# A change to a kernel

A Trainium2 kernel in raw Bass. Each change is traced through the code before it is run; then its result is given, and at the end why.

## The inputs

From the reference program:

~~~python
D_MODEL = 1024
BATCH = 1
SEQ = 256
DEPTH = 2
HEAD_DIM = 64
NSA_HEADS = 8
NSA_GROUPS = 2
NSA_HPG = NSA_HEADS // NSA_GROUPS
CMP_LEN = 32
CMP_STRIDE = 16
CMP_HIDDEN = 256
SEL_BLK = 64
N_SEL = 16
WINDOW = 512
DSA_HEADS = 8
DSA_KV_RANK = 128
IDX_HEADS = 8
IDX_DIM = 64
DSA_TOPK = 256
DIFF_HEADS = 8
DIFF_DIM = 64
D_FF = 4 * D_MODEL
NUM_BUCKETS = 32
MAX_DISTANCE = 128
REL_HEADS = NSA_HEADS + DSA_HEADS
QBLK = 128
N_EVEN = (DEPTH + 1) // 2
N_ODD = DEPTH // 2
ALPHA = (2 * DEPTH) ** 0.25
BETA = (8 * DEPTH) ** -0.25
NEG_INF = -1e30
BIG = 1e9
EPS = 1e-5
NSA_Q = NSA_HEADS * HEAD_DIM
NSA_KV = 2 * NSA_GROUPS * HEAD_DIM
NSA_GATE = NSA_HEADS * 3
DSA_Q = DSA_HEADS * HEAD_DIM
EVEN_SIZES = (NSA_Q, NSA_KV, NSA_KV, NSA_KV, NSA_GATE, DSA_Q, DSA_KV_RANK, IDX_HEADS * IDX_DIM, IDX_DIM, IDX_HEADS)
EVEN_IN = sum(EVEN_SIZES)
EVEN_OUT = NSA_Q + DSA_HEADS * HEAD_DIM
ODD_IN = 3 * DIFF_HEADS * 2 * DIFF_DIM
ODD_OUT = DIFF_HEADS * 2 * DIFF_DIM
DEPTH_2 = 1
CONV_W = 5
def setup_inputs(seed=0):
    out = dict(first_inputs(seed))
    for name, value in second_inputs(seed + 1).items():
        if name != "x":
            out[name + "_2"] = value
    return out
def setup_inputs(seed=0):
    import zlib
    import numpy as np
    out = dict(_drawn_inputs(seed))
    spreads = {}
    factors = {'nsa_pe_k': 19.988,
     'dsa_kv_norm': 8.0,
     'diff_subln': 8.0,
     'dn_out_norm_2': 11.687,
     'q_norm_2': 27.356,
     'k_norm_2': 27.284,
     'norm_mix_post_2': 3.6,
     'norm_mlp_pre_2': 13.642,
     'norm_mlp_post_2': 51.804}
    for name, (base, spread) in spreads.items():
        noise = np.random.default_rng([zlib.crc32(name.encode()), seed]).standard_normal(out[name].shape)
        drawn = base * np.exp(spread * noise) if base else spread * noise
        out[name] = __import__('jax').numpy.asarray(drawn.astype(out[name].dtype))
    for name, factor in factors.items():
        out[name] = (out[name] * factor).astype(out[name].dtype)
    return out
~~~

## The kernel

This version passes the check below. Parts that the changes do not touch are left out, as marked.

~~~python
import math
from contextlib import ExitStack
from functools import partial
import numpy as np
import concourse.bass as bass
from concourse import mybir
F32 = mybir.dt.float32
F32R = mybir.dt.float32r
ALU = mybir.AluOpType
ACT = mybir.ActivationFunctionType
AX_X = mybir.AxisListType.X
ROOTS = "natural_log_exp_and_others"
P = 128
D = 1024
KT = D // P
# ... lines 16 to 31 left out
HALF = 64
# ... lines 33 to 36 left out
CW = SLOT // KT
# ... lines 38 to 57 left out
    at = np.where(dist >= 0, t5_bucket(dist), NUM_BUCKETS)
    return np.ascontiguousarray(rows[at].transpose(0, 2, 1))
def square_masks():
# ... lines 61 to 63 left out
    j = i // HALF * HALF + np.arange(HALF)[None, :]
# ... lines 65 to 79 left out
COLUMNS = (("ident", P), ("c", KT), ("ada_b", 96), ("ln_g", 4 * KT), ("ln_b", 4 * KT), ("mix_pre", KT),
           ("mlp_pre", KT), ("subln", 1), ("dn_norm", 1), ("pe_k", 16), ("pe_v", 16), ("conv", 60))
COL_AT = {}
for _name, _n in COLUMNS:
    COL_AT[_name] = (sum(n for _, n in COLUMNS[:len(COL_AT)]), _n)
N_COLS = sum(n for _, n in COLUMNS)
# ... lines 86 to 92 left out
class Signal:
# ... lines 94 to 99 left out
    def stage(self, name):
        if name not in self.sems:
            self.sems[name] = self.ctx.enter_context(self.nc.semaphore(f"{self.engine}_{name}"))
# ... lines 103 to 113 left out
    def at(self, *name):
        return self.told.get(name, (None, 1)) if self.counting else self.told[name]
# ... lines 116 to 127 left out
    def at(self, name, times=1):
        return self.sems.get(name), 16 * times
# ... lines 130 to 136 left out
    def take(self, e, name, signal, *told, hold=False):
        i = self.free.pop(0)
        if self.emptied[i] is not None:
            of, what = self.emptied[i]
            e.wait_ge(*of.at(*what))
        self.emptied[i] = (signal, told)
        self.by_name[name] = i
        if not hold:
            self.free.append(i)
        return self.t[i]
# ... lines 147 to 158 left out
        self.at, self.top = 0, 0
    def take(self, name, *shape, rows=P, dtype=F32, at=None):
        n = int(np.prod(shape))
        if at is None:
            at, self.at = self.at, self.at + -(-n // 8) * 8
        assert self.base + 4 * (at + n) <= self.end, (name, at, n, (self.end - self.base) // 4)
        self.top = max(self.top, at + n)
        t = self.nc.alloc_sbuf_tensor_at(name, [P, n], dtype, offset=self.base + 4 * at)
        a = t[0:rows, :]
        if len(shape) == 2:
            return a.rearrange("p (a b) -> p a b", a=shape[0])
        if len(shape) == 3:
            return a.rearrange("p (a b c) -> p a b c", a=shape[0], b=shape[1])
        return a
# ... lines 173 to 181 left out
    for step in range(N_UP + LAG):
# ... lines 183 to 200 left out
WIDTH = {"nsa_w2_k": HALF, "nsa_w2_v": HALF, "nsa_w1_k": 256, "nsa_w1_v": 256}
def piece_shape(piece):
    name, _, kind, *at_n = piece
    return (P, KT, sum(at_n[1::2])) if kind == "cols" else (P, at_n[1], WIDTH.get(name, D))
def raw_name(key):
    return "raw_" + (key if isinstance(key, str) else "_".join(str(k) for k in key))
# ... lines 207 to 213 left out
        at, n = at_n
        w = w[:, at * n:at * n + n, :]
    return np.ascontiguousarray(w).reshape(P, -1)
def program(nc, I, out):
    ctx = ExitStack()
    with ctx:
        mem = Memory(nc)
        pe, act, vec, pool = (Signal(nc, ctx, n) for n in ("tensor", "scalar", "vector", "gpsimd"))
        landed = Landed(nc, ctx)
        ps = Banks(nc, ctx)
# ... lines 224 to 228 left out
        c_act = mem.take("c_act", KT)
        c_exp = mem.take("c_exp", KT)
# ... lines 231 to 236 left out
        n_hl = KT * L2 + KT * SEQ
# ... lines 238 to 253 left out
        hH, hL = x_split = halves(0, KT, SEQ)
        oH, oL = halves(KT * L2, KT, SEQ)
        uH, uL = oH, oL
        spare_at = mem.at
        n_tok = mem.take("n_tok", QT, D)
        y_tmp = mem.take("y_tmp", QT, D)
        hT = mem.take("hT", KT, SEQ)
# ... lines 261 to 264 left out
        ada_cols = mem.take("ada_cols", 4, KT)
        mod_cols = mem.take("mod_cols", 2, KT)
# ... lines 267 to 275 left out
        raw = mem.take("raw", 4, SEQ)
# ... lines 277 to 283 left out
        ckvT = mem.take("ckvT", SEQ)
        iw = mem.take("iw", QT, 8)
        kvn_row = mem.take("kvn_row", P, at=relu_at + 864)
        top8 = mem.take("top8", QT, 8)
        gel = mem.take("gel", 2, 2, 30)
        kcT = mem.take("kcT", 2, NCMP)
        v_cmp = mem.take("v_cmp", 2, HALF)
        pc = mem.take("pc", QT * 8, 32)
        w_uv = mem.take("w_uv", 512)
        pcT = mem.take("pcT", 2, SEQ)
        ukT = mem.take("ukT", 4, P)
        NB = 4
        zb = mem.take("zb", NB, UC, at=spare_at)
        pT = mem.take("pT", NB, UC, at=spare_at + NB * UC)
        sq = mem.take("sq", QT, P, at=spare_at + 2 * NB * UC)
        bc = mem.take("bc", QT * 8, NCMP, at=spare_at + 2 * NB * UC + 256)
        blk = mem.take("blk", 2, 16, 32, at=spare_at)
        hid = mem.take("hid", 2, 120, at=spare_at + 1024)
        hid_part = mem.take("hid_part", 2, SEQ, at=spare_at + 1264)
        fold = mem.take("fold", 30, at=spare_at + 1776)
        c_wide = mem.take("c_wide", KT, 32, at=spare_at + 1808)
        w2 = mem.take("w2", 2, 2, HALF, at=spare_at + 3568)
        ik_tok = mem.take("ik_tok", QT, HALF, at=spare_at + 3824)
        isc = mem.take("isc", UC, at=ln_at)
        taken = mem.take("taken", UC, at=ln_at + UC)
        relu = mem.take("relu", 2, UC, at=ln_at + 2 * UC)
        olat = mem.take("olat", 2, SEQ, at=ln_at + 4 * UC)
        cst = mem.take("cst", 4, QT * 8, at=relu_at)
        ust = mem.take("ust", NB, 8, at=relu_at + 64)
        dbias = mem.take("dbias", 2, UC, at=relu_at + 96)
        highs.append(mem.take("high2", SLOT, dtype=F32R, at=phase_base + 4640))
        lows.append(mem.take("low2", SLOT, dtype=F32R, at=phase_base + 4640 + SLOT))
        late_at = phase_base + 160
        LATE = 9
        all_masks = mem.take("masks", 6 * P + (2 * JOIN + 1) * HALF, at=late_at)
        masks = all_masks[:, 0:6 * P].rearrange("p (a b) -> p a b", a=6)
        half_masks = all_masks[:, 6 * P:].rearrange("p (a b) -> p a b", a=2 * JOIN + 1)
        after = late_at + (6 + 2 * LEVELS) * P
        a_log_row, dtb_row = mem.take("a_log_row", 8, at=after), mem.take("dtb_row", 8, at=after + 8)
        qk_norm_row = mem.take("qk_norm_row", 2, 64, at=after + 16)
        rope = mem.take("rope", 3, 64, at=after + 144)
        meta_x = mem.take("meta_x", D, rows=META, at=after + 336)
# ... lines 326 to 339 left out
        ada = lambda l, j: [("ada", l, j, 0), ("ada", l, j, 1)]
        raw_ = lambda *name: [("raw", name if len(name) > 1 else name[0])]
# ... lines 342 to 348 left out
        LOADS = [
            *ada(0, 0), *ada(0, 2), *ada(0, 1), *ada(0, 3), *raw_("kv"), *w(0, 1, 2), *ada(0, 4), ("ada", 0, 5, 0),
            *raw_("cmp", 0, 0), *raw_("cmp", 0, 1), *raw_("cmp", 1, 0), ("ada", 0, 5, 1), *raw_("cmp", 1, 1), ("ada", 0, 6, 0),
            *w(3), *raw_("ksv"), *raw_("vwg"), *w(4), ("ada", 0, 6, 1), ("ada", 0, 7, 0), *w(5), ("ada", 0, 7, 1), *w(6),
            ("ada", 0, 8, 0), *w(7), ("ada", 0, 8, 1), *w(8), *ada(0, 9), *w(9, 10, 11),
            *mlp_loads(MLP0, {2 + 2 * i: a for i, a in enumerate(
                [ada(0, 10), ada(0, 11), *[ada(1, j) for j in range(10)]])}),
            *w(*range(OD, MLP1)),
            *mlp_loads(MLP1, {2: ada(1, 10), 4: ada(1, 11)}),
            *w(IN2, IN2 + 1, IN2 + 2), *raw_("ba"), *w(*range(IN2 + 3, OUT2 + 4)), *w(*range(MLP2, MLP2 + 2 * N_UP))]
        o_lands = [mem.take(f"o_land{i}", KT, SEQ, at=split_at[i] + KT * L2) for i in range(2)]
        LANDS = {"o_high": o_lands[0], "o_low": o_lands[1], "x_tok": x_tok, "hT": hT}
        LAND_OF = ("o_high", "o_low", "x_tok", "o_high", "o_low", "x_tok", "o_high", "o_low", "x_tok", "hT")
        BY_SELF = {("ada", 0, 4 + i // 2, i % 2): (name, LAND_OF[:i].count(name) + 1) for i, name in enumerate(LAND_OF)}
        LAND_BEFORE = {item: [o for o in BY_SELF if BY_SELF[o] == (name, nth - 1)] for item, (name, nth) in BY_SELF.items()}
        LOAD_AT = {item: k for k, item in enumerate(LOADS)}
        RING = [item for item in LOADS if item not in BY_SELF]
        RING_AT = {item: k for k, item in enumerate(RING)}
        def item_shape(item):
            if item[0] == "ada":
                return (P, 4, 512)
            return piece_shape(WEIGHTS[item[1]] if item[0] == "w" else RAW[item[1]])
        def source(item):
            if item[0] == "ada":
                return I["ada_halves"][item[1], item[2], item[3]]
            if item[0] == "raw":
                return I[raw_name(item[1])][:, :]
            return I["chunks"][item[1], :, 0:int(np.prod(item_shape(item)[1:]))]
        def in_ring(item):
            if item in BY_SELF:
                t = LANDS[BY_SELF[item][0]].rearrange("p a b -> p (a b)")
                return shaped(t, item_shape(item))
            return shaped(ring[RING_AT[item] % SLOTS], item_shape(item))
        def ring_part(item):
            if item in BY_SELF:
                return in_ring(item).rearrange("p a b -> p (a b)")
            return ring[RING_AT[item] % SLOTS][:, 0:int(np.prod(item_shape(item)[1:]))]
        def ring_landed(item):
            if item in BY_SELF:
                return landed.at("by_" + BY_SELF[item][0], BY_SELF[item][1])
            k = RING_AT[item]
            return landed.at(f"ring{k % SLOTS}", k // SLOTS + 1)
        def low_made(c):
            return vec.at("low", c)
# ... lines 393 to 399 stand in the diff
            e.wait_ge(*ring_landed(("w", c)))
            if BEFORE[c] >= 0:
                e.wait_ge(*pe.at("used", BEFORE[c]))
            e.activation(weights(c)[0], in_ring(("w", c)), ACT.Copy).then_inc(*act.up("high", c))
        def lower_weights(e, c):
            high, low = weights(c)
            e.wait_ge(*act.at("high", c))
            e.tensor_tensor(low, in_ring(("w", c)), high.bitcast(F32), ALU.subtract).then_inc(*vec.up("low", c))
        def split_mm(e, out_, a, b, start, stop):
            (ah, al), (bh, bl) = a, b
            e.matmul(out_, ah, bh, start=start, stop=False)
            e.matmul(out_, ah, bl, start=False, stop=False)
            return e.matmul(out_, al, bh, start=False, stop=stop)
        def feature_product3(e, w, c0, src, toks, out_):
            for k in range(KT):
                last = split_mm(e, out_, (w[0][:, k, c0:c0 + P], w[1][:, k, c0:c0 + P]),
                                (src[0][:, k, toks], src[1][:, k, toks]), k == 0, k == KT - 1)
            return last
        def token_product3(e, w, n_cols, src, toks, out_):
            for k in range(KT):
                last = split_mm(e, out_, (src[0][:, k, toks], src[1][:, k, toks]),
                                (w[0][:, k, 0:n_cols], w[1][:, k, 0:n_cols]), k == 0, k == KT - 1)
# ... lines 422 to 430 left out
                last = e.matmul(out_, src[:, k, toks], w[:, k, c0:c0 + n_cols], start=k == 0, stop=k == n - 1)
            return last
        def rsqrt(e, dst, src, scale, eps, *told):
            n = src.shape[0]
            e.activation(dst, src, ACT.Ln, bias=eps[0:n, 0:1], scale=scale).then_inc(*act.up())
            e.wait_ge(*act.now())
            e.activation(dst, dst, ACT.Exp, scale=-0.5).then_inc(*act.up(*told))
        def keep_running(e, n, *name):
            if n:
                b = ps.take(e, ("idle", *name), pe, "idle", *name)
                for _ in range(n):
                    m = e.matmul(b[:, 0:P], ident, ident, start=True, stop=True)
                m.then_inc(*pe.up("idle", *name))
        def idle_products(e, b, n):
            for _ in range(n):
                e.matmul(b[:, 0:P], ident, ident, start=True, stop=True)
# ... lines 447 to 452 stand in the diff
            for k in range(4):
                m = e.matmul(b[32 * k:32 * k + 32, :], c_wide[:, 4 * kc + k, :], w_[:, k, :], start=kc == 0, stop=kc == 1)
            m.then_inc(*pe.up("ada", 0, j, kc))
        def ada_parts(e, j):
            n = ADA_N[0, j]
            e.wait_ge(*pe.at("ada", 0, j, 1))
            if n >= 2:
                e.wait_ge(*pe.at("ada_sum", n - 2))
            e.activation(ada_acc[:, n % 2, :], ps.of(("parts", j))[:, :], ACT.Copy).then_inc(*act.up("ada", 0, j, 1))
        def ada_op(e, l, j, i):
            n, kc, k = ADA_N[l, j], i // 4, i % 4
            acc, w_ = ada_acc[:, n % 2, :], in_ring(("ada", l, j, kc))
            c_ = c_act[:, i:i + 1]
            if k == 0:
                e.wait_ge(*ring_landed(("ada", l, j, kc)))
            if i == 0:
                e.wait_ge(*pe.at("ada_sum", n - 2))
                e.tensor_scalar(acc, w_[:, k, :], c_, None, ALU.mult).then_inc(*vec.up("ada_op", l, j, i))
            else:
                e.wait_ge(*vec.at("ada_op", l, j, i - 1))
                e.scalar_tensor_tensor(acc, w_[:, k, :], c_, acc, ALU.mult, ALU.add).then_inc(*vec.up("ada_op", l, j, i))
            if k == 3:
                vec.also("ada", l, j, kc)
        def ada_half(e, l, j, kc):
            for k in range(4):
                ada_op(e, l, j, 4 * kc + k)
        def ada_sum(e, l, j):
# ... lines 480 to 486 stand in the diff
                for i in range(4):
                    m = e.matmul(b[:, i:i + 1], acc[:, i * P:(i + 1) * P], ones[:, 0:1], start=True, stop=True)
            m.then_inc(*pe.up("ada_sum", n))
        def ada_put(e, l, j):
            n, part, half = ADA_N[l, j], j // 2, j % 2
            b = ps.of(("ada", n))
            e.wait_ge(*pe.at("ada_sum", n))
            if part in (2, 5):
                rows = gate_rows[:, part // 3, half_cols(half)]
                e.wait_ge(*landed.at(f"gate{part // 3}", l + 1))
                e.scalar_tensor_tensor(rows, b[:, :], 1.0, rows, ALU.add, ALU.add).then_inc(*vec.up("ada_put", n))
            else:
                which = {0: 0, 1: 1, 3: 2, 4: 3}[part]
                e.tensor_tensor(ada_cols[:, which, half * 4:half * 4 + 4], b[:, 0:4], col("ada_b", l * 48 + j * 4, 4),
                                ALU.add).then_inc(*vec.up("ada_put", n))
        def gate_load(e, l, g):
# ... lines 503 to 507 left out
        def modulation(e, sub, ln, *told):
# ... lines 509 to 515 left out
            e.tensor_tensor(mod_cols[:, 1, :], mod_cols[:, 0, :], col("ln_b", ln * KT, KT), ALU.mult).then_inc(*vec.up())
# ... lines 517 to 519 left out
            e.tensor_tensor(mod_cols[:, 0, :], mod_cols[:, 0, :], col("ln_g", ln * KT, KT), ALU.mult).then_inc(*vec.up(*told))
        HALVES = (slice(0, HALF), slice(HALF, P))
# ... lines 522 to 528 left out
        def compress_tensor(e, kv):
            b = ps.take(e, ("hidden", kv), act, "hid_part", kv)
            for lc in range(2):
                w_ = in_ring(("raw", ("cmp", kv, lc)))
                e.wait_ge(*ring_landed(("raw", ("cmp", kv, lc))))
# ... lines 534 to 539 left out
                m.then_inc(*pe.up("raw", ("cmp", kv, lc)))
# ... lines 541 to 549 left out
        def ev_tensor(e):
            e.wait_ge(*landed.at("cols"))
            e.wait_ge(*vec.at("ones"))
            e.wait_ge(*vec.at("c_wide"))
            for n, j in enumerate((0, 2, 1, 3)):
                ps.take(e, ("parts", j), act, "ada", 0, j, 1)
                for kc in range(2):
                    ada_products(e, j, kc)
                keep_running(e, 8 if n < 3 else 3, "parts", j)
                ada_sum(e, 0, j)
# ... lines 560 to 562 left out
            w_ = in_ring(("raw", "kv"))
            e.wait_ge(*ring_landed(("raw", "kv")))
            for i in range(2):
# ... lines 566 to 568 left out
                for t in range(QT):
                    for k in range(4 * i, 4 * i + 4):
                        m = e.matmul(ps.of(("kv", t))[:, 0:P + 8 + HALF], hT[:, k, tok(t)], w_[:, k, :], start=k == 0, stop=k == KT - 1)
            m.then_inc(*pe.up("raw", "kv"))
            for i in range(2):
                e.wait_ge(*vec.at("h", i))
            project(e, 0, "raw")
# ... lines 576 to 583 left out
            for t in range(QT):
                m = e.transpose(b[0:HALF, tok(t)], ik_tok[:, t, :], ident)
            m.then_inc(*pe.up("ik"))
            project(e, 2, "iq1")
            ada_sum(e, 0, 4)
# ... lines 589 to 599 left out
            ada_sum(e, 0, 5)
            w_ = in_ring(("raw", "ksv"))
            b = ps.take(e, "ks", act, "ks")
            e.wait_ge(*ring_landed(("raw", "ksv")))
# ... lines 604 to 607 left out
            m.then_inc(*pe.up("raw", "ksv"))
            project(e, 3, "kw", 1)
            w_ = in_ring(("raw", "vwg"))
            b = ps.take(e, "vwg", act, "gates_in")
            e.wait_ge(*ring_landed(("raw", "vwg")))
            for t in range(QT):
                m = token_product(e, w_, 0, P + 24, hT, tok(t), b[:, t * 160:t * 160 + P + 24])
            m.then_inc(*pe.up("raw", "vwg"))
            project(e, 4, "q0")
            ada_sum(e, 0, 6)
            b = ps.take(e, "kc", act, "kc")
            e.wait_ge(*landed.at("w2", 2))
            e.wait_ge(*vec.at("gelu"))
            for i in range(2):
                m = e.matmul(b[0:HALF, 0:30], w2[:, 0, i, :], gel[:, 0, i, :], start=i == 0, stop=i == 1)
            m.then_inc(*pe.up("raw", "w2k"))
            b = ps.take(e, "vc", act, "vc")
            for g in range(2):
                for i in range(2):
                    m = e.matmul(b[0:NCMP, HALVES[g]], gel[:, 1, i, g * NCMP:(g + 1) * NCMP], w2[:, 1, i, :],
                                 start=i == 0, stop=i == 1)
            m.then_inc(*pe.up("raw", "w2v"))
            project(e, 5, "q1")
            e.wait_ge(*act.at("q1", 1))
            e.wait_ge(*act.at("kc"))
# ... lines 633 to 659 left out
        def ev_scalar(e):
# ... lines 661 to 663 left out
            for i, (js, mine) in enumerate((((0, 2), range(0, 4)), ((1, 3), range(4, 6)))):
                for j in js:
                    ada_parts(e, j)
# ... lines 667 to 678 left out
            e.wait_ge(*pe.at("raw", "kv"))
# ... lines 680 to 687 left out
            for t in range(QT):
                e.activation(ik_tok[:, t, :], ps.of(("kv", t))[:, P + 8:P + 8 + HALF], ACT.Copy).then_inc(
                    *(act.up("ik_tok") if t else act.up()))
            for i in range(2):
                e.wait_ge(*pe.at("product", "raw", i))
                for g in range(2):
                    s_ = ps.of(("raw", i))[HALVES[g], :]
                    e.activation(raw[0:HALF, 2 * i + g, :], s_[:, 0:SEQ], ACT.Copy).then_inc(*act.up())
                    c = e.activation(raw[HALF:P, 2 * i + g, 0:SEQ - 1], s_[:, 1:SEQ], ACT.Copy)
                    c.then_inc(*(act.up("raw", i) if g else act.up()))
# ... lines 698 to 702 left out
            e.activation(ikT[0:HALF, :], ps.of("ik")[0:HALF, 0:SEQ], ACT.Copy).then_inc(*act.up())
            e.activation(ikT[HALF:P, :], ps.of("ik")[0:HALF, 0:SEQ], ACT.Copy).then_inc(*act.up("ik"))
            pair_copy(e, iqT, "iq1", 2)
            for kv in range(2):
                e.wait_ge(*pe.at("raw", ("cmp", kv, 1)))
# ... lines 708 to 720 left out
            e.wait_ge(*pe.at("raw", "ksv"))
# ... lines 722 to 727 left out
            e.wait_ge(*pe.at("raw", "vwg"))
# ... lines 729 to 736 left out
            e.wait_ge(*pe.at("raw", "w2k"))
            for half in range(2):
                c = e.activation(kcT[HALVES[half], :, :], ps.of("kc")[0:HALF, 0:30].rearrange("p (g n) -> p g n", g=2),
                                 ACT.Copy)
                c.then_inc(*(act.up("kc") if half else act.up()))
            e.wait_ge(*pe.at("raw", "w2v"))
            for base in range(0, P, 32):
                c = e.activation(v_cmp[base:base + NCMP, :, :],
                                 ps.of("vc")[0:NCMP, 0:2 * HALF].rearrange("p (g n) -> p g n", g=2), ACT.Copy)
# ... lines 746 to 761 left out
        def ev_vector(e):
# ... lines 763 to 767 left out
            e.tensor_scalar(c_exp, col("c", 0, KT), -EXP_MAX, None, ALU.max).then_inc(*vec.up("c_exp"))
# ... lines 769 to 773 left out
            e.tensor_tensor(c_act, col("c", 0, KT), c_exp, ALU.mult).then_inc(*vec.up())
            e.memset(c_wide, 0.0).then_inc(*vec.up())
            e.wait_ge(*vec.now())
            e.tensor_copy(c_wide[:, :, 0], c_act).then_inc(*vec.up("c_wide"))
            e.memset(blk, 0.0).then_inc(*vec.up("blk_zero"))
            for i in range(2):
                half = slice(4 * i, 4 * i + 4)
                ada_put(e, 0, i)
                ada_put(e, 0, 2 + i)
# ... lines 783 to 802 left out
            e.wait_ge(*act.at("raw", 1))
            e.wait_ge(*vec.at("blk_zero"))
            for kv in range(2):
                pe_ = col("pe_v" if kv else "pe_k", 0, 16)
                for g in range(2):
                    even = raw[:, 2 * kv + g, :].rearrange("p (n l j) -> p l n j", l=8, j=2)[:, :, :, 0]
# ... lines 809 to 816 left out
            ada_put(e, 0, 4)
# ... lines 818 to 830 left out
            ada_put(e, 0, 5)
# ... lines 832 to 841 left out
            ada_put(e, 0, 6)
# ... lines 843 to 951 left out
        def head_out_scalar(e, i, name, stage):
            e.wait_ge(*pe.at(*name))
            if stage == "nsa" and i == 0:
                e.wait_ge(*vec.at("ada", 0, 7, 1))
# ... lines 956 to 1007 left out
        def two_values_tensor(e, d):
            h, branch = NSA[2 * d]
            g, c0, i = h // 4, BRANCH[branch][1], h // 2
            v_ = lambda t: v_sw[:, t, c0 + g * HALF:c0 + (g + 1) * HALF]
# ... lines 1012 to 1029 left out
        def attention_tensor(e):
            for d in range(8):
# ... lines 1032 to 1034 left out
                if d == 0:
                    project(e, 6, "dq0")
                    turn_compressed(e)
                    ada_sum(e, 0, 7)
                elif d < 3:
                    if d == 1:
                        e.wait_ge(*low_made(7))
                    b = ps.take(e, ("dq1", d - 1), act, "dq1", d - 1)
                    feature_product3(e, weights(7), (d - 1) * P, x_split, ALL, b[:, 0:SEQ]).then_inc(
                        *pe.up("product", "dq1", d - 1))
                    if d == 2:
                        pe.also("used", 7)
                elif d < 7:
                    js = (2 * d - 6, 2 * d - 5)
                    for j in js:
                        ps.take(e, ("ql", j), act, "ql", j)
                    if d == 3:
                        e.wait_ge(*act.at("dq1", 1))
# ... lines 1053 to 1058 stand in the diff
                    unit_turn_tensor(e, 2 * d - 2, pool)
            e.wait_ge(*act.at("ql", 7))
            sparse_logits_tensor(e, 0)
            unit_turn_tensor(e, 13, pool)
            sparse_logits_tensor(e, 1)
            two_values_tensor(e, 6)
            out_begin(e, "y0")
            e.wait_ge(*vec.at("o", "nsa", 1))
            out_step(e, "y0", EV_OUT, heads_of(0), True)
            for r in range(2):
                unit_turn_tensor(e, 14 + r, pool)
            for step in range(2, 8 + 4):
                if step < 8:
                    sparse_logits_tensor(e, step)
                if step == 2:
                    two_values_tensor(e, 7)
# ... lines 1075 to 1082 stand in the diff
                h = step - 3
                if 0 <= h < 8:
                    b, p_ = ps.take(e, ("olat", h), act, "olat", h), pT_of(DSA0 + h)
                    e.wait_ge(*act.at("pT", DSA0 + h))
                    e.matmul(b[:, 0:SEQ], ckv[:, 0, :], p_[:, 0:SEQ], start=True, stop=False)
                    e.matmul(b[:, P:SEQ], ckv[:, 1, :], p_[:, SEQ:UC], start=False, stop=True).then_inc(
                        *pe.up("values", DSA0 + h))
                h = step - 4
                if h >= 0:
                    pair = ("heads", 4 + h // 2)
                    if h % 2 == 0:
                        ps.take(e, pair, vec, "o", "dsa", 4 + h // 2, hold=True)
                        if h == 0:
                            e.wait_ge(*landed.at("w_uv"))
                    e.wait_ge(*act.at("olat", h))
                    e.matmul(ps.of(pair)[HALVES[h % 2], 0:SEQ], w_uv[:, h * HALF:(h + 1) * HALF], olat[:, h % 2, :],
                             start=True, stop=True).then_inc(*pe.up("project", h))
# ... lines 1100 to 1106 stand in the diff
            def turn_copy(u):
                unit_turn_scalar(e, u, slot_free(u, pe, "values"))
            for d in range(8):
                if d >= 2:
                    turn_copy(2 * d - 3)
                unit_logits_scalar(e, 2 * d)
                if d == 5:
                    round_weights(e, EV_OUT)
                if 3 <= d < 7:
                    for j in (2 * d - 6, 2 * d - 5):
                        e.wait_ge(*pe.at("ql", j))
                        e.activation(qlatT[:, j, :], ps.of(("ql", j))[:, 0:SEQ], ACT.Copy).then_inc(*act.up("ql", j))
                if d >= 1:
                    if d < 3:
                        e.wait_ge(*pe.at("product", "dq1", d - 1))
                        e.activation(dqT[:, d + 1, :], ps.of(("dq1", d - 1))[:, 0:SEQ], ACT.Copy, scale=SCALE).then_inc(
# ... lines 1123 to 1128 stand in the diff
                if d >= 3 and d % 2:
                    head_out_scalar(e, (d - 3) // 2, ("heads", (d - 3) // 2), "nsa")
            turn_copy(13)
            unit_logits_scalar(e, DSA0)
            unit_logits_scalar(e, DSA0 + 1)
            round_weights(e, EV_OUT + 1)
            turn_copy(14)
            turn_copy(15)
            for step in range(2, 8 + 4):
                if step == 2:
                    head_out_scalar(e, 3, ("heads", 3), "nsa")
                if step < 8:
                    unit_logits_scalar(e, DSA0 + step)
                h = step - 2
                if 0 <= h < 8:
                    turn_copy(DSA0 + h)
                if step in (3, 8):
# ... lines 1146 to 1159 left out
            e.max(top8[:, t, :], taken[:, c]).then_inc(*vec.up("top", r, t))
        def select_replace(e, r, t):
            c = PARTS[t][1]
            e.wait_ge(*vec.at("top", r, t))
            e.match_replace(taken[:, c], top8[:, t, :], taken[:, c], REPLACED).then_inc(*vec.up("taken", r, t))
        def attention_vector(e):
            def coefficient(u):
                if u < 0:
                    return
                st = st_of(u)
                e.wait_ge(*act.at("e", u))
                if u >= DSA0:
                    e.reciprocal(st[:, 4:6], st[:, 2:4]).then_inc(*vec.up("coef", u))
                    return
                h, branch = NSA[u]
                e.reciprocal(st[:, 4:6], st[:, 2:4]).then_inc(*vec.up("sums", u))
# ... lines 1176 to 1185 stand in the diff
                        e.wait_ge(*vec.at("z", DSA0 + h - 2))
                    e.tensor_tensor(dbias[:, h % 2, 0:P], bias[:, 8 + h, P:SEQ], taken[:, 0:P], ALU.add).then_inc(
                        *vec.up("dbias", h))
            def sparse_logits_vector(h):
                e.wait_ge(*vec.at("dbias", h))
                e.wait_ge(*pool.at("dbias", h))
                unit_logits_vector(e, DSA0 + h, dbias[:, h % 2, 0:P], dbias[:, h % 2, P:UC],
                                   slot_free(DSA0 + h, pe, "turn"))
            for u in range(len(NSA)):
                h = NSA[u][0]
                unit_logits_vector(e, u, bias[:, h, P:SEQ], bias[:, h, :], slot_free(u, pe, "turn"))
                if u == 2:
                    e.wait_ge(*pool.at("isc"))
                    e.tensor_copy(taken, isc).then_inc(*vec.up("taken", -1, 0))
                    vec.also("taken", -1, 1)
                rounds = SELECTS.get(u, ())
                for r, t in rounds:
                    select_largest(e, r, t)
                coefficient(u - 1)
                for r, t in rounds:
                    select_replace(e, r, t)
                if u == 1:
# ... lines 1208 to 1213 stand in the diff
                    e.tensor_scalar(taken, taken, -1e38, 1.0, ALU.is_le, ALU.subtract).then_inc(*vec.up("chosen"))
                    e.wait_ge(*vec.at("chosen"))
                    e.tensor_scalar(taken, taken, -NEG, None, ALU.mult).then_inc(*vec.up("mask"))
                if u % 4 == 3 and u >= 7:
                    head_out_vector(e, u // 4 - 1, ("heads", u // 4 - 1), "nsa")
            e.wait_ge(*vec.at("mask"))
            mask_bias(0)
            mask_bias(1)
            for h in range(2):
# ... lines 1223 to 1230 stand in the diff
                if step == 2:
                    head_out_vector(e, 3, ("heads", 3), "nsa")
                if step < 8:
                    sparse_logits_vector(step)
# ... lines 1235 to 1251 stand in the diff
                e.tensor_tensor(dbias[:, h % 2, P:UC], bias[:, 8 + h, :], taken[:, P:UC], ALU.add).then_inc(
                    *pool.up("dbias", h))
            for u in range(DSA0 + 8):
                if u == 14:
                    e.wait_ge(*vec.at("mask"))
                    mask_bias(0)
                    mask_bias(1)
                h = u - DSA0 + 2
                if 2 <= h < 8:
                    e.wait_ge(*vec.at("z", DSA0 + h - 2))
                    mask_bias(h)
                unit_scale_gpsimd(e, u)
        def features_tensor(e, tag, t, src, by, rows=P, ready=None):
            for i in range(2):
                b = ps.take(e, ("T", tag, t, i), by[i], "h_put", tag, t, i)
                e.wait_ge(*(ready or (act, vec)[i]).at("normed", tag, t))
# ... lines 1268 to 1287 left out
        def feature_high(e, by, tag, t, i, dst, halves_, at, rows=P):
# ... lines 1289 to 1291 left out
        def feature_low(e, tag, t, i, dst, halves_, at, rows=P):
# ... lines 1293 to 1374 left out
        def mlp_tensor(e, tag, base, between, beside={}):
            u_of = lambda i: [(uH[:, i % US * KW + k, :], uL[:, i % US * KW + k, :]) for k in range(KW)]
            for step in range(N_UP + LAG):
# ... lines 1378 to 1392 left out
                if step in between:
                    ada_sum(e, *between[step])
# ... lines 1395 to 1420 left out
        def mlp_vector(e, tag, base, tmp, between, beside={}):
            end = len(WEIGHTS)
            lower_weights(e, base + 2)
            for step in range(N_UP + LAG):
# ... lines 1425 to 1432 left out
                if step in between:
                    ada_put(e, *between[step])
# ... lines 1435 to 1447 left out
        o_tok = mem.take("o_tok", 2, 2 * SEQ, at=spare_at + 2 * NB * UC)
# ... lines 1449 to 1645 left out
        mem.at = after_cols
# ... lines 1647 to 1653 left out
        u2T = mem.take("u2T", KT, L2)
# ... lines 1655 to 1663 left out
        mem.at = two_at
        d1_at = [split_at[i // 4] + i % 4 * 512 for i in range(8)] + [split_at[i // 2] + KT * L2 + i % 2 * 512 for i in range(4)]
        first_bufs = [{n: mem.take(f"d0_{n}", 4, P) for n in BUFS},
                      {n: mem.take(f"d1_{n}", 4, P, at=d1_at[i]) for i, n in enumerate(BUFS)}]
        assert mem.at <= two_at + KT * L2 + D + 12 * (L2 + 4)
        early_at = [RING_ENDS[(RING_AT["w", OUT2 + 2] + d) % SLOTS] - SLOT for d in range(2)]
        late_bufs = [RING_ENDS[(RING_AT["w", OUT2 + 4] + d) % SLOTS] - SLOT for d in range(2)]
        last_bufs = [{**{n: mem.take(f"d{d}_{n}_last", 4, P, at=early_at[d] + i * 512) for i, n in enumerate(("a", "aT", "w"))},
                      **{n: mem.take(f"d{d}_{n}_last", 4, P, at=late_bufs[d] + i * 512) for i, n in enumerate(("x", "xT", "bek", "qdec"))},
                      "bv": mem.take(f"d{d}_bv_last", 4, P, at=after_cols + 8 * L2 + d * 512),
                      "qk": first_bufs[d]["qk_last"]} for d in range(2)]
        meta_bufs = [{**{n: mem.take(f"d{d}_{n}_meta", 4, META, at=early_at[d] + 3 * 512 + i * 64)
# ... lines 1676 to 1681 left out
        mem.at = phase_base + 4640
# ... lines 1683 to 1696 left out
        mem.at = after_cols
        n_end = mem.take("n_end", QT, D)
        h_end = mem.take("h_end", KT, SEQ)
# ... lines 1700 to 1704 left out
        wH, wL = halves(0, KT, L2)
# ... lines 1706 to 1709 left out
        mix_pre = col("mix_pre", 0, KT)
# ... lines 1711 to 1804 left out
        def in_tensor(e, axial):
# ... lines 1806 to 1818 left out
            w_ = in_ring(("raw", "ba"))
            e.wait_ge(*ring_landed(("raw", "ba")))
# ... lines 1821 to 1823 left out
            m.then_inc(*pe.up("raw", "ba"))
# ... lines 1825 to 1901 left out
        def in_vector(e, axial):
# ... lines 1903 to 1923 left out
            e.wait_ge(*pe.at("raw", "ba"))
# ... lines 1925 to 1969 left out
        def steps_of(axial, n):
            for _ in range(n):
                next(axial)
# ... lines 1973 to 1981 left out
        def by_half(b, rows, n, at=0, groups=4):
            return b[rows, at:at + groups * HALF].rearrange("p (g c) -> p g c", g=groups)[:, :, 0:n]
        def halves_of(k, B, C, real, back):
# ... lines 1985 to 1987 left out
            w = B["w"].rearrange("p a b -> p (a b)")[:, 0:4 * HALF].rearrange("p (g c) -> p g c", g=4)
            return HALVES, HALVES[back], HALVES[1 - back], x, w
        before = {(0, 0): (0, 2), (0, 1): (0, 0), (1, 1): (1, 2), (1, 0): (1, 1)}
        def delta_tensor(e, d, t, first):
            C, back, cols_, real, v_ = of_chunk(d, t)
            k = (d, t)
            B, S = buf[k], state[d]
            n_levels = LEVELS if real else 4
            M1 = masks[0:C, back, 0:C]
            parts, near, far, xs, ws = halves_of(k, B, C, real, back)
            N = HALF if real else C
            at = lambda h: slice(h * HALF, h * HALF + N)
# ... lines 2000 to 2033 left out
            for l in range(1, n_levels):
                b = ps.take(e, ("w", k, l), vec, "w", k, l)
                e.wait_ge(*vec.at("x", k, l - 1))
                for h in range(4):
                    if l == JOIN:
                        m = e.matmul(b[far, at(h)], B["aT"][near, h, far], xs[near, h, :], start=True, stop=True)
                    else:
                        for r in parts:
# ... lines 2042 to 2047 left out
                for h in range(4):
# ... lines 2049 to 2051 left out
                    if l < n_levels - 1:
                        for r in parts:
                            e.matmul(b[r, at(h)], xs[r, 4 + h, :], ws[r, h, :], start=True, stop=True)
                    for r in parts:
# ... lines 2056 to 2163 left out
        def delta_vector(e, d, t, first):
# ... lines 2165 to 2170 left out
            parts, near, far, xs, ws = halves_of(k, B, C, real, back)
            N = HALF if real else C
# ... lines 2173 to 2197 left out
            for r in parts:
# ... lines 2199 to 2204 left out
            for r in parts:
# ... lines 2206 to 2212 left out
            for l in range(1, n_levels):
# ... lines 2214 to 2226 left out
                elif l == JOIN - 1:
                    e.tensor_tensor(xs[near, 0:4, :], xs[near, 0:4, :], by_half(b, near, N), ALU.subtract).then_inc(*vec.up("x", k, l))
                    for r in parts:
                        e.tensor_tensor(B["xT"][r, :, r], xs[r, 4:8, :], by_half(b, r, N, 4 * HALF), ALU.subtract).then_inc(*vec.up())
                    vec.also("xT", k, l)
                elif l == n_levels - 1:
                    e.tensor_tensor(xs[:, 4:8, :], xs[:, 4:8, :], by_half(b, slice(0, C), N, 4 * HALF), ALU.subtract).then_inc(
# ... lines 2234 to 2263 left out
        def beside_axial(chunks, axial):
            live, waiting, n = [], list(CHUNKS), 0
            while live or waiting:
# ... lines 2267 to 2270 left out
                for i, c in enumerate(live):
                    if next(c, "end") != "end":
                        left.append(c)
                    while done * len(live) < steps * (i + 1):
                        next(axial, None)
# ... lines 2276 to 2278 left out
            for _ in axial:
# ... lines 2280 to 2494 left out
        def end_scalar(e):
            mlp_pre = col("mlp_pre", 0, KT)
# ... lines 2497 to 2539 left out
        def end_vector(e):
# ... lines 2541 to 2565 left out
            feature_puts(e, vec, "y2", 1, 1, h_end, P, col("mlp_pre", 0, KT), None, P)
# ... lines 2567 to 2662 left out
            if ln:
                e.wait_ge(*vec.at("x", ("y0", "m0", "y1")[ln - 1], QT - 1))
            else:
                e.wait_ge(*vec.at("o", "dsa", 7))
            for i, name in enumerate(("ln_g", "ln_b")):
                e.dma_start(ln_rows[:, i, :], I[name][ln // 2, ln % 2].partition_broadcast(P)).then_inc(*landed.up("ln_rows"))
        def early_loads(e):
            e.dma_start(hT[:, 0:4, :], I["xT"][:, 0:4, :]).then_inc(*landed.up("xT"))
        def second_loads(e):
            e.dma_start(hT[:, 4:8, :], I["xT"][:, 4:8, :]).then_inc(*landed.up("xT"))
            e.dma_start(kvn_row, I["dsa_kv_norm"][0].partition_broadcast(P)).then_inc(*landed.up("kvn"))
        def mixer_loads(e):
            e.dma_start(bias, I["bias_by_distance"][:, :, :]).then_inc(*landed.up("bias"))
            e.dma_start(ukT, I["ukT"][:, :, :]).then_inc(*landed.up("bias"))
            e.dma_start(w_uv, I["dsa_w_uv"][0].rearrange("r h d -> r (h d)")).then_inc(*landed.up("w_uv"))
            e.dma_start(lam, I["diff_lam"][0].rearrange("a d -> (a d)").partition_broadcast(P)).then_inc(*landed.up("lam"))
        def compression_loads(e):
# ... lines 2680 to 2686 stand in the diff
            e.wait_ge(*pe.at("out", "y1", QT - 1))
            e.dma_start(all_masks, I["square_masks"][:, :]).then_inc(*landed.up("late"))
            e.dma_start(a_log_row, I["a_log_2"][0].rearrange("a b -> (a b)").partition_broadcast(P)).then_inc(*landed.up("late"))
            e.dma_start(dtb_row, I["dt_bias_2"][0].rearrange("a b -> (a b)").partition_broadcast(P)).then_inc(*landed.up("late"))
            e.dma_start(qk_norm_row[:, 0, :], I["q_norm_2"][0].partition_broadcast(P)).then_inc(*landed.up("late"))
            e.dma_start(qk_norm_row[:, 1, :], I["k_norm_2"][0].partition_broadcast(P)).then_inc(*landed.up("late"))
            e.dma_start(meta_x, I["meta_tokens_2"][:, :]).then_inc(*landed.up("late"))
            for t in range(3):
                r = TT_ROWS[t]
                e.dma_start(rope[0:r, t, :], I["rope_tables"][t * P:t * P + r, :]).then_inc(*landed.up("late"))
        def post_mix_load(e):
            for d in range(2):
                e.wait_ge(*pe.at("s", (d, 2)))
            e.dma_start(post_mix, I["norm_mix_post_2"][0].partition_broadcast(P)).then_inc(*landed.up("post"))
        def post_mlp_load(e):
            e.wait_ge(*vec.at("dn", 1))
            e.dma_start(post_mlp, I["norm_mlp_post_2"][0].partition_broadcast(P)).then_inc(*landed.up("post"))
        BESIDE = {2: early_loads, 4: second_loads, LOAD_AT["ada", 0, 5, 0]: lambda e: gate_load(e, 0, 0), LOAD_AT["ada", 0, 6, 1]: compression_loads, LOAD_AT["ada", 0, 8, 0]: mixer_loads,
                  LOAD_AT["w", MLP0 + 2]: residual_load, LOAD_AT["w", 8]: lambda e: gate_load(e, 0, 1),
                  LOAD_AT["w", MLP0 + 4]: lambda e: row_loads(e, 0), LOAD_AT["w", OD + 4]: lambda e: row_loads(e, 1),
                  LOAD_AT["ada", 1, 4, 0]: lambda e: gate_load(e, 1, 0), LOAD_AT["ada", 1, 10, 0]: lambda e: gate_load(e, 1, 1),
# ... lines 2708 to 2712 left out
        def sync(e):
            e.dma_start(cols_t, I["columns"][:, :]).then_inc(*landed.up("cols"))
            for k, item in enumerate(LOADS):
                if k in BESIDE:
                    BESIDE[k](e)
                if item in BY_SELF:
                    if item == ("ada", 0, 8, 1):
                        e.wait_ge(*pe.at("raw", "vwg"))
                    for before in LAND_BEFORE[item]:
                        e.wait_ge(*vec.at(*before))
                    e.dma_start(ring_part(item), source(item)).then_inc(*landed.up("by_" + BY_SELF[item][0]))
                    continue
                n = RING_AT[item]
                if n >= SLOTS:
                    e.wait_ge(*ring_free(RING[n - SLOTS]))
                if item in DELTA_ENDS:
                    e.wait_ge(*DELTA_ENDS[item]())
                e.dma_start(ring_part(item), source(item)).then_inc(*landed.up(f"ring{n % SLOTS}"))
# ... lines 2731 to 2750 left out
def prepare(inputs):
# ... lines 2752 to 2754 left out
    arrays["xT"] = np.ascontiguousarray(np.asarray(inputs["x"])[0].T.reshape(KT, P, SEQ).transpose(1, 0, 2))
# ... lines 2756 to 2764 left out
    ada = np.asarray(inputs["ada_w"]).reshape(2, 2, 4, P, 12, 512)
    arrays["ada_halves"] = np.ascontiguousarray(ada.transpose(0, 4, 1, 3, 2, 5)).reshape(2, 12, 2, P, SLOT)
# ... lines 2767 to 2779 left out
~~~

## The check

Each version is built for the chip and then run in the instruction-level simulator with its race detector on. The run must end, and the outputs must be finite and agree with the reference within bounds. A version can fail by a data race, a semaphore race, a deadlock, NaN or inf, wrong values, a read of memory that it has not written, or a refusal by the build. The simulator fills memory that was never written with NaN and refuses most reads of bytes that still belong to an earlier tile. The race detector takes semaphore waits and drains, with what follows from them, as order. Queue order serves between TensorE's matmuls and transposes, except in the row-tile case below; on another engine it does not order a compute instruction's write after an earlier compute instruction's read, whatever the distance. It also counts as data races, when nothing orders them, two engines on one PSUM bank and 32-partition quadrant, reads included; two matmuls from different row tiles of one tiling mode into one bank and quadrant; and two Pool instructions in which different Q7 cores both read or both write the same 16 partitions, the cores being counted from each operand's start partition. A wait on an engine's compute instruction covers its earlier compute instructions. Most reads of SBUF or PSUM bytes last written under another tensor's name are refused, padding included.

## Change 1, to the kernel above

~~~diff
--- before.py
+++ after.py
@@ -393,7 +393,7 @@
         def ring_free(item):
             if item[0] == "w":
                 return low_made(item[1])
-            return (pe if item[0] == "raw" or item[1] == 0 and item[2] < 4 else vec).at(*item)
+            return (pe if item[0] == "raw" or item[1] == 0 and item[2] in ON_TENSOR else vec).at(*item)
         def weights(c):
             return shaped(highs[PLACE[c]], piece_shape(WEIGHTS[c])), shaped(lows[PLACE[c]], piece_shape(WEIGHTS[c]))
         def round_weights(e, c):
@@ -447,6 +447,7 @@
         IDLE = {"y0": (0, 16, 11), "m0": (8, 16, 11), "y1": (0, 16, 11), "b2": (12, 30, 10), "y2": (4, 24, 10)}
         ADA_ORDER = [(0, 0), (0, 2), (0, 1), (0, 3), *[(0, j) for j in range(4, 12)], *[(1, j) for j in range(12)]]
         ADA_N = {a: n for n, a in enumerate(ADA_ORDER)}
+        ON_TENSOR = (0, 1, 2, 3, 8, 9)
         def ada_products(e, j, kc):
             w_, b = in_ring(("ada", 0, j, kc)), ps.of(("parts", j))
             e.wait_ge(*ring_landed(("ada", 0, j, kc)))
@@ -480,7 +481,7 @@
             n = ADA_N[l, j]
             acc = ada_acc[:, n % 2, :]
             b = ps.take(e, ("ada", n), vec, "ada_put", n)
-            e.wait_ge(*(act if l == 0 and j < 4 else vec).at("ada", l, j, 1))
+            e.wait_ge(*(act if l == 0 and j in ON_TENSOR else vec).at("ada", l, j, 1))
             if j // 2 in (2, 5):
                 m = e.matmul(b[:, :], ones, acc, start=True, stop=True)
             else:
@@ -1053,6 +1054,12 @@
                     for j in js:
                         e.matmul(ps.of(("ql", j))[:, 0:SEQ], ukT[HALVES[j % 2], j // 2, :], dqT[HALVES[j % 2], j // 2, :],
                                  start=True, stop=True).then_inc(*pe.up("ql", j))
+                if d in (3, 5):
+                    ps.take(e, ("parts", 8 + d // 4), act, "ada", 0, 8 + d // 4, 1)
+                    for kc in range(2):
+                        ada_products(e, 8 + d // 4, kc)
+                if d in (4, 6):
+                    ada_sum(e, 0, 8 + d // 5)
                 if d >= 2:
                     two_values_tensor(e, d - 2)
                 if d >= 1:
@@ -1075,8 +1082,6 @@
                 h = step - 2
                 if 0 <= h < 8:
                     unit_turn_tensor(e, DSA0 + h, pool)
-                if step == 6:
-                    ada_sum(e, 0, 8)
                 if step == 3:
                     e.wait_ge(*vec.at("o", "nsa", 3))
                     out_step(e, "y0", EV_OUT + 1, heads_of(1), False)
@@ -1100,7 +1105,6 @@
                     if h % 2:
                         pe.also(*pair)
                         ps.give(pair)
-            ada_sum(e, 0, 9)
             e.wait_ge(*vec.at("o", "dsa", 7))
             out_tail(e, "y0", (EV_OUT + 2, EV_OUT + 3), (heads_of(2), heads_of(3)))
         def attention_scalar(e):
@@ -1123,6 +1127,8 @@
                             *act.up("dq1", d - 1))
                     turn_copy(2 * d - 2)
                 unit_logits_scalar(e, 2 * d + 1)
+                if d in (3, 5):
+                    ada_parts(e, 8 + d // 4)
                 if d == 0:
                     pair_copy(e, dqT, "dq0", 0, SCALE)
                     turned_scalar(e)
@@ -1176,10 +1182,6 @@
                 e.wait_ge(*vec.at("sums", u))
                 e.tensor_tensor(st[:, 4:6], st[:, 4:6], gates[:, :, 3 * h + 1 + branch], ALU.mult).then_inc(
                     *vec.up("coef", u))
-            parts = iter([(j, i) for j in range(8, 10) for i in range(8)])
-            def modulation_part():
-                j, i = next(parts)
-                ada_op(e, 0, j, i)
             def mask_bias(h):
                 if h < 8:
                     if h >= 2:
@@ -1208,6 +1210,8 @@
                     ada_put(e, 0, 7)
                 if u == 11:
                     lower_weights(e, EV_OUT)
+                if u in (9, 13):
+                    ada_put(e, 0, 8 + u // 13)
                 if u == 14:
                     for t in range(2):
                         e.wait_ge(*vec.at("taken", 7, t))
@@ -1223,8 +1227,6 @@
                 sparse_logits_vector(h)
                 coefficient(DSA0 + h - 1)
                 mask_bias(h + 2)
-                for _ in range(2):
-                    modulation_part()
             coefficient(DSA0 + 1)
             lower_weights(e, EV_OUT + 1)
             for step in range(2, 8 + 4):
@@ -1235,17 +1237,11 @@
                 if 2 < step < 9:
                     coefficient(DSA0 + step - 1)
                 mask_bias(step + 2)
-                if step < 8:
-                    for _ in range(2):
-                        modulation_part()
-                if step == 6:
-                    ada_put(e, 0, 8)
                 if step in (3, 8):
                     lower_weights(e, EV_OUT + 2 + step // 8)
                 h = step - 4
                 if h >= 0 and h % 2:
                     head_out_vector(e, 4 + h // 2, ("heads", 4 + h // 2), "dsa")
-            ada_put(e, 0, 9)
             lower_weights(e, MLP0)
         def attention_gpsimd(e):
             def mask_bias(h):
@@ -2680,7 +2676,7 @@
             for kv in range(2):
                 e.dma_start(w2[:, kv].rearrange("p a b -> p (a b)"), I[raw_name(("w2k", "w2v")[kv])][:, :]).then_inc(*landed.up("w2"))
         def residual_load(e):
-            e.wait_ge(*vec.at("ada", 0, 8, 0))
+            e.wait_ge(*pe.at("ada", 0, 8, 0))
             for t in range(QT):
                 e.dma_start(x_tok[:, t, :], I["x"][0, tok(t), :]).then_inc(*landed.up("x_tok"))
         def late_loads(e):
~~~

### Trace

1. Hunks in order.
 - `ring_free`: for `("ada", 0, j, kc)` the slot's reader is taken as TensorE when `j in ON_TENSOR`.
 - `ON_TENSOR = (0, 1, 2, 3, 8, 9)` is new.
 - `ada_sum`: its wait moves to `act` for j = 8, 9.
 - `attention_tensor`: at d = 3, 5 it takes a bank `("parts", 8)` / `("parts", 9)` and runs `ada_products`; at d = 4, 6 it runs `ada_sum` 8, 9. The old sums at step 6 and after the loop go.
 - `attention_scalar`: `ada_parts` at d = 3, 5 writes `ada_acc`.
 - `attention_vector`: `modulation_part` and its 16 `ada_op` calls go; `ada_put` 8, 9 move to u = 9, 13.
 - `residual_load`: waits on `pe` for `("ada", 0, 8, 0)`.

2. Indices. d = 3: `8 + 3 // 4` = 8; d = 5: `8 + 5 // 4` = 9. d = 4: `8 + 4 // 5` = 8; d = 6: `8 + 6 // 5` = 9. u = 9: `8 + 9 // 13` = 8; u = 13: 9. All agree, and each part is made, summed and put in order.

3. Names for the waits. `ada_products` ends with `pe.up("ada", 0, j, kc)`, `ada_parts` with `act.up("ada", 0, j, 1)`. `ring_free(("ada", 0, 9, kc))` and `residual_load` therefore name increments that exist on `pe`, and `ada_sum` names one that exists on `act`. Does any landing still wait on `vec` for part 8? `LAND_BEFORE` gives predecessors only: `("ada", 0, 8, 0)` is the third `x_tok` landing, so it waits for `("ada", 0, 6, 1)`; `("ada", 0, 8, 1)` is the first in `hT` and has none. Part 8 is nobody's predecessor in `BY_SELF`, so those waits stay valid.

4. Landed data. `("ada", 0, 8, 0)` comes to `x_tok` and `("ada", 0, 8, 1)` to `hT`; `ada_products` waits `ring_landed` for each. The residual load into `x_tok` waits for the products of half 0, the only reads of that landing. Closed by `e.wait_ge(*pe.at("ada", 0, 8, 0))`.

5. `ada_acc`. `ADA_N[0, 8]` = 8, so row 0; `ada_parts` waits `pe.at("ada_sum", 6)`, the last reader of row 0. Part 9 uses row 1 and waits for sum 7, which TensorE issues at d = 0. The next user of row 0 is n = 10 on VectorE, whose first `ada_op` waits for `ada_sum` 8, and that sum waited for ScalarE's copy. Both rows are ordered.

6. Can the new order hang? At d = 3 TensorE issues products of 8 and goes on; ScalarE reaches `ada_parts` after `unit_logits_scalar(7)`. TensorE needs that copy only at d = 4. VectorE's `ada_put` 8 at u = 9 needs the sum of d = 4; the loop for d = 4 handles units 8 and 9. At u = 13 the sum of d = 6 is the matching one. The order of the printed calls contains no backward need. For the loads, part 9 follows `("w", 8)` in `LOADS`; `SLOTS` is among the left-out lines, so the exact predecessor cannot be named. The lowering of chunk 7 is needed already at d = 1, and ScalarE rounds `EV_OUT` before its `ada_parts` at d = 5, so no cycle is visible in the printed lines.

7. Operands of the moved product. `ada_products` multiplies `c_wide[:, 4 * kc + k, :]` by `w_[:, k, :]` into `b[32 * k:32 * k + 32, :]`. The four outputs start at partitions 0, 32, 64, 96, each [32, 512] in fp32: one bank of 2 KiB. The Trainium skill's PSUM page gives zero regions per bank and quadrant, so the four accumulations starting at `kc == 0` do not clear each other. Legal for the engine.

8. Who wrote `c_wide`, and does it still stand at d = 3? `ev_vector` does `e.memset(c_wide, 0.0)` and `e.tensor_copy(c_wide[:, :, 0], c_act)` at the start. Its place is `at=spare_at + 1808`, with 8 · 32 = 256 words: spare_at + 1808 to + 2064. Until this change its readers were the products of j = 0 to 3, all in `ev_tensor` before attention.

9. What else lies there? `zb` begins at `spare_at` with `NB * UC` words, and `pT` at `spare_at + NB * UC`. `NB` = 4. For `UC`: the DSA values read `p_[:, SEQ:UC]` against `b[:, P:SEQ]`, which is P = 128 wide, so `UC` = 256 + 128 = 384. Hence `zb` covers + 0 to + 1536 and `pT` covers + 1536 to + 3072. Buffer 0 of `pT` is + 1536 to + 1920, buffer 1 is + 1920 to + 2304. The whole of `c_wide` lies in these two: 112 words of each row in buffer 0, 144 in buffer 1.

10. Are they written before d = 3 on TensorE? ScalarE's `turn_copy(2 * d - 2)` at d = 1 is unit 0, and at d = 2 `turn_copy(2 * d - 3)` is unit 1. The body of `pT_of` is left out, but four buffers are rotated over the units, and `turn_copy` waits through `slot_free(u, pe, "values")`. By d = 3 ScalarE has copied units 0 to 2, and unit 3 follows in that trip. TensorE at d = 2 runs `two_values_tensor(e, 0)`, the values of the first pair, which need `pT` of units 0 and 1. Its wait is in left-out lines; the DSA form prints it as `e.wait_ge(*act.at("pT", DSA0 + h))`. The products of part 8 follow this in TensorE's program.

11. Could a later write restore `c_wide`? The diff adds none, and `c_wide` is not moved. The printed writers are only the memset and the copy of `ev_vector`. The first stationary operand at d = 3, `c_wide[:, 0, :]`, spans + 1808 to + 1840, inside `pT` buffer 0, so its bytes were last written as `pT`. The check refuses such a read. On the chip it would feed softmax weights in place of `c`, giving a wrong gate of the MLP's modulation.

12. Is a race met first? The next write of buffer 0 is unit 4, after `unit_turn_tensor(e, 2 * d - 2, pool)` at d = 3, which TensorE issues behind the products; unit 5 uses buffer 1 a trip later. The copy needs that turn's completion, and the skill's TensorE page states that matmuls complete in program order. The earlier writes of units 0 and 1 precede through the values' wait. So no unordered pair is evident here; the stale read stands alone.

13. Weighing. Semaphore names, `ada_acc`, landings and the index arithmetic close. The certain fault is the read of `c_wide` after `pT` has taken over its bytes, met at the first added product at d = 3 on every schedule. Wrong values would only come after that refusal. The forecast is a refused read of another tensor's data.

Verdict before the run: it reads memory that it has not written, or goes out of bounds (chance of passing: 3 in 100).

### Result

The version read memory that it had not written, or went out of bounds.

~~~text
RuntimeError: Attempt to read data for sbuf tensor c_wide_112 (id: 69) accessed memory that's potentially conflicting with
  - pT_105 (line 166, 
~~~

## Trying a fix

Step 11 found this fault: `c_wide_112` is the moved operand, `pT_105` its overwriter; line 166 is `alloc_sbuf_tensor_at` in `take`, where the message is cut. A repair needs 256 surviving words; the dead `w2` fits exactly, and ending at + 3824 misses `ik_tok`.

~~~diff
--- before.py
+++ after.py
@@ -304,4 +304,5 @@
         c_wide = mem.take("c_wide", KT, 32, at=spare_at + 1808)
         w2 = mem.take("w2", 2, 2, HALF, at=spare_at + 3568)
+        c_late = mem.take("c_late", KT, 32, at=spare_at + 3568)
         ik_tok = mem.take("ik_tok", QT, HALF, at=spare_at + 3824)
         isc = mem.take("isc", UC, at=ln_at)
@@ -453,5 +454,6 @@
             e.wait_ge(*ring_landed(("ada", 0, j, kc)))
             for k in range(4):
-                m = e.matmul(b[32 * k:32 * k + 32, :], c_wide[:, 4 * kc + k, :], w_[:, k, :], start=kc == 0, stop=kc == 1)
+                c_ = (c_wide if j < 4 else c_late)[:, 4 * kc + k, :]
+                m = e.matmul(b[32 * k:32 * k + 32, :], c_, w_[:, k, :], start=kc == 0, stop=kc == 1)
             m.then_inc(*pe.up("ada", 0, j, kc))
         def ada_parts(e, j):
@@ -1056,4 +1058,5 @@
                                  start=True, stop=True).then_inc(*pe.up("ql", j))
                 if d in (3, 5):
+                    e.wait_ge(*vec.at("c_late"))
                     ps.take(e, ("parts", 8 + d // 4), act, "ada", 0, 8 + d // 4, 1)
                     for kc in range(2):
@@ -1209,4 +1212,7 @@
                 if u == 1:
                     ada_put(e, 0, 7)
+                    e.memset(c_late, 0.0).then_inc(*vec.up())
+                    e.wait_ge(*vec.now())
+                    e.tensor_copy(c_late[:, :, 0], c_act).then_inc(*vec.up("c_late"))
                 if u == 11:
                     lower_weights(e, EV_OUT)
~~~

VectorE fills all 256 words of `c_late` at u = 1, after `ada_put` 7 has waited for a TensorE sum issued behind both `w2` products, so those reads are over. TensorE waits for the copy before parts 8 and 9. No space is added. The remaining risks are a left-out user of these bytes during attention, and a fault in banks or loads that the refused read hid; a pass is the likelier outcome. Chance of passing: 82 in 100.

The patched version passed the check.

The pass bears out the cause: with the late products reading `c_late`, the refusal is gone, and parts 8 and 9 stay on TensorE. The patch cures the fault, at the price of a second fill by VectorE; it was not run on a chip. "`c_wide_112` is the moved operand" is inexact: the change added calls of `ada_products` that read `c_wide`, in place of VectorE's `ada_op` calls, which read `c_act`; `c_wide` kept its place. The wait at d = 5 repeats the one at d = 3.

## Why change 1 failed

The deciding rule is the check's: most reads of bytes last written under another tensor's name are refused. Before the change, the only readers of `c_wide` were the products of j = 0 to 3 in `ev_tensor`, and ScalarE waits for them in `ada_parts` before it fills `pT` in attention.

A chip would be harmed as well: by the code's addresses the product would take `pT` values in place of `c_act` and the zeros beside it, with no error (not run).

The trace in hindsight. The forecast was right, with the right pair. Steps 8 to 11 decided it.

Step 11 is false in "giving a wrong gate of the MLP's modulation": j = 8, 9 give `part` = 4, while the gates are parts 2 and 5. `ada_put` sends part 4 to `ada_cols` with `which` = 3. The step also writes `c` where `c_wide` holds `c_act`.

The recount of 112 and 144 words, and of `UC` = 384, holds. Step 10 rested on the unprinted body of `pT_of` and an unprinted wait; the message bears out that `pT` had taken the bytes. Step 6 left the ring order open through the unprinted `SLOTS`; the patched version keeps the order of loads, and its run ended, which settles the doubt for the check. The absence of a race with the later writes in step 12 was not tested: in the patched version the late products no longer read bytes of `pT`.

To carry over. When a change adds a later read of a buffer in a kernel that overlays buffers by fixed offsets, work out the word range of every operand that the new code reads, constants such as `c_wide` included, and compare it with the buffers filled in between.
